# Two layers of attention, gated mixing and routed expert MLPs

A Trainium2 kernel in Tile, and a series of changes to it. Each change is traced through the code, then its result is given.

The kernel runs a 512-token, 1024-wide block in two layers: attention or a gated mixing stage feeds `mix_out`, and `moe` then applies 16 routed experts. In `moe` a Python loop goes through `UNITS[l]`: `gather` collects token rows from `hdr`, `gemm1`, `glu`, `to_hT` and `gemm2` run on the tensor, scalar and vector engines, and `store` writes rows of `ydr` that `collect` and `combine` add to `X`. `gemm2` of a unit runs one trip late through `pend` and `fin`, and tokens beyond an expert's capacity go through up to ten blocks under nested `tc.If` in `more`. Weights are prefetched into the 28 slots of tag `s`, rows into the eight slots of tag `u`, and scratch into the nine slots of tag `t2`. Dependencies between tiles are tracked automatically, and a tile waits for a free slot of its tag at its first write.

## The inputs

The reference program's inputs, by name, type and shape:

~~~text
x: float32 [1, 512, 1024]
c: float32 [1, 1024]
ctx: float32 [1, 256, 1024]
c_ctx: float32 [1024]
w_mod: float32 [2, 1024, 6144]
b_mod: float32 [2, 6144]
ln1_g: float32 [2, 1024]
ln1_b: float32 [2, 1024]
ln2_g: float32 [2, 1024]
ln2_b: float32 [2, 1024]
router_w: float32 [1024, 16]
router_bias: float32 [16]
moe_w1: float32 [2, 16, 1024, 512]
moe_w3: float32 [2, 16, 1024, 512]
moe_w2: float32 [2, 16, 512, 1024]
a_w_qkv: float32 [1, 1024, 1536]
a_w_o: float32 [1, 1024, 1024]
a_sink: float32 [1, 16]
b_w_in: float32 [1, 1024, 2048]
b_b_in: float32 [1, 2048]
b_ln_g: float32 [1, 1024]
b_ln_b: float32 [1, 1024]
b_w_s: float32 [1, 8, 128, 128]
b_b_s: float32 [1, 128, 8]
b_w_out: float32 [1, 1024, 1024]
c_w_in: float32 [0, 1024, 3072]
c_w_conv: float32 [0, 3, 1024]
c_w_out: float32 [0, 1024, 1024]
~~~

## The kernel

This version passes the check below. Parts that the changes do not touch are left out, as marked.

~~~python
import math
from contextlib import ExitStack, contextmanager
import concourse.bass as bass
import concourse.tile as tile
from concourse import mybir
from concourse._compat import with_exitstack
F32 = mybir.dt.float32
F32R = mybir.dt.float32r
BF = mybir.dt.bfloat16
I32 = mybir.dt.int32
AF = mybir.ActivationFunctionType
OP = mybir.AluOpType
AX = mybir.AxisListType
ALPHA = 4.0 ** 0.25
EPS = 1e-5
D = 1024
T = 512
NT = 4
E = 16
NEG = -1.0e30
OOB = 16384.0
NS, NP, NU = 28, 12, 8
LOOK = 25
VIS = ([(-1, 128), (-1, 128), (0, 128), (1, 128), (6, 64), (7, 64), (2, 128), (3, 128), (8, 64), (9, 64), (4, 128),
        (5, 128), (10, 64), (11, 64), (12, 64), (13, 64)],
       [(-1, 128), (-1, 128), (4, 64), (5, 64), (0, 320), (6, 64), (1, 256), (7, 64), (8, 64), (2, 192), (9, 64),
        (3, 128), (10, 64), (11, 64), (12, 64), (13, 64)])
NOV = 10
NR = E - 2
def units_of(l):
    r, row = [], NOV * 128
    for v, (_, cap) in enumerate(VIS[l]):
        for o in range(0, cap, 128):
            r.append((v, o, min(128, cap - o), row))
            row += r[-1][2]
    return r, row
UNITS = [units_of(l)[0] for l in range(2)]
ZR = [units_of(l)[1] - 128 for l in range(2)]
C_ID, C_COS, C_SIN, C_T16, C_PAIR, C_MISC, C_CAP, C_KEEP = 0, 128, 384, 640, 896, 912, 944, 1072
C_MP, C_MN, C_IOTA, C_TRI, C_SEL, C_SELX, C_END = 1072, 1200, 1328, 1456, 1584, 1712, 1840
def make_consts():
    import numpy as np
    a = np.zeros((128, C_END), np.float32)
    i = np.arange(128)
    a[:, C_ID:C_ID + 128] = np.eye(128)
# ... lines 46 to 53 left out
    sgn = np.tile(np.concatenate([-np.ones(16), np.ones(16)]), 2)[None, :]
# ... lines 55 to 79 left out
def hybrid_kernel(ctx: ExitStack, tc: tile.TileContext, A, out):
    nc = tc.nc
    V, SC, PE, GP, SP = nc.vector, nc.scalar, nc.tensor, nc.gpsimd, nc.sync
    cst = ctx.enter_context(tc.tile_pool(name="cst", bufs=1))
    S = ctx.enter_context(tc.tile_pool(name="s", bufs=NS))
    XP = ctx.enter_context(tc.tile_pool(name="xp", bufs=6))
    sm = ctx.enter_context(tc.tile_pool(name="sm", bufs=1))
    ps = ctx.enter_context(tc.tile_pool(name="ps", bufs=2, space=bass.MemoryType.PSUM))
    dr = ctx.enter_context(tc.tile_pool(name="dr", bufs=1, space=bass.MemoryType.DRAM))
    pass
    uid = [0]
    def nid():
        uid[0] += 1
        return uid[0]
    def slot(shape, dt=F32, nm="s"):
        return S.tile(shape, dt, name=f"{nm}{nid()}", tag="s")
    def xslot(shape, dt=F32, nm="x"):
        return XP.tile(shape, dt, name=f"{nm}{nid()}", tag="x")
    def pslot():
        return PP[0].tile([128, 640], F32, name=f"P{nid()}", tag="P")
    def hslot(shape, dt=F32, nm="h"):
        return PP[0].tile(shape, dt, name=f"{nm}{nid()}", tag="h")
    def uslot(shape, dt=F32, nm="u"):
        return PP[0].tile(shape, dt, name=f"{nm}{nid()}", tag="u")
    def psA():
        return ps.tile([128, 1024], F32, name=f"pa{nid()}", tag="A", bufs=2)
    def psB():
        return ps.tile([128, 512], F32, name=f"pb{nid()}", tag="B", bufs=2)
    def psT(dt=F32):
        return ps.tile([128, 512], dt, name=f"pt{nid()}", tag="T", bufs=2)
    def small(shape, dt=F32, nm="m", bufs=2):
        return sm.tile(shape, dt, name=f"{nm}_{nid()}", tag=nm, bufs=bufs)
    def tt2(shape, dt=F32, nm="t"):
        return sm.tile(shape, dt, name=f"{nm}_{nid()}", tag="t2", bufs=9)
# ... lines 114 to 118 left out
    for j in range(48):
        pieces += [("mt", 1, j)]
        if 20 <= j < 20 + 2 * NOV and j % 2:
            pieces += [("zero", (j - 20) // 2)]
    pieces += [("wo", j) for j in range(8)]
    def moe_pieces(l):
        r, us = [], UNITS[l]
        def use(v, js):
            r.extend(p for p in [("moe", l, v, j) for j in js] if p not in r)
        for i, (v, o, n, row) in enumerate(us):
            use(v, range(8))
            if i:
                use(us[i - 1][0], range(8, 12))
            if i == 1:
                use(v, range(8, 12))
        use(us[-1][0], range(8, 12))
        return r
# ... lines 136 to 140 left out
    KSPLIT = ("qkv", "wo", "winv", "winu", "wout")
    raws, pairs, wdma = {}, {}, [None]
    issued, nsplit = [0], [0]
    LS, LR = [4], [8]
    limit = [pos["moe", 0, 2, 0]]
    regs = {}
    def issue(n):
        while issued[0] < min(n, limit[0]):
# ... lines 149 to 154 left out
            if p[0] == "zero":
                with tc.issue_after(wdma[0].ins):
                    SP.dma_start(ydr[p[1] * 128:(p[1] + 1) * 128, :].rearrange("p (a b) -> p a b", b=128),
                                 zero[:, None, :].to_broadcast([128, D // 128, 128]))
# ... lines 159 to 166 left out
            issued[0] += 1
    why = "an expert's number, and a count of blocks that the number of tokens bounds"
    def fetch(l, r, j, t):
        if (l, r) not in regs:
            regs[l, r] = nc.values_load(RT[l]["int"][0:1, r:r + 1], engines=[mybir.EngineType.SP], min_val=0,
                                        max_val=E - 1, skip_runtime_bounds_check_because=why)
        SP.dma_start(t, A["moe"][l, bass.ds(regs[l, r], 1), j].rearrange("a p n -> (a p) n"))
    def split(src):
        hi = slot([128, 1024], F32R, "wh")
        lo = slot([128, 1024], F32R, "wl")
        SC.copy(hi, src)
        V.tensor_sub(lo, src, hi.bitcast(F32))
        return hi, lo
    def ensure_split(n):
        while nsplit[0] < min(n, limit[0]):
            p = pieces[nsplit[0]]
            if p[0] not in KSPLIT:
                if p[0] == "zero":
                    issue(nsplit[0] + 1)
                elif nsplit[0] not in used:
                    return
            else:
                issue(nsplit[0] + 1)
                pairs[p] = split(raws[p])
            nsplit[0] += 1
    used = set()
    def raw(*p):
        i = pos[p]
        used.add(i)
        issue(i + 1)
        return raws[p]
    def hl(*p):
        ensure_split(pos[p] + 1)
        return pairs[p]
    def adv(*p):
        i = pos[p]
        issue(i + 1 + LR[0])
        ensure_split(i + 1 + LS[0])
        issue(i + 1 + LS[0] + LR[0])
    zero = cst.tile([128, 128], F32, name="zero")
    GP.memset(zero, 0.0)
    cols = cst.tile([128, 328], F32, name="cols")
    SP.dma_start(cols, A["cols"])
# ... lines 210 to 217 left out
    cc = cst.tile([128, C_KEEP], F32, name="cc")
    SP.dma_start(cc, A["consts"][:, :C_KEEP])
    issue(10)
    sinkv = cst.tile([128, 16], F32, name="sinkv")
    SP.dma_start(sinkv, A["sink"].to_broadcast([128, 16]))
    rb = cst.tile([128, 16], F32, name="rb")
    SP.dma_start(rb, A["rbias"].to_broadcast([128, 16]))
    onesf = cst.tile([128, 128], F32, name="onesf")
    GP.memset(onesf, 1.0)
    idf = cc[:, C_ID:C_ID + 128]
    cs = cst.tile([128, 8, 32], F32, name="cs")
    SC.activation(cs[:, :, 0:16], cvec[:, 0:8, None].to_broadcast([128, 8, 16]), AF.Silu)
    SC.activation(cs[:, :, 16:32], cvec[:, 8:16, None].to_broadcast([128, 8, 16]), AF.Silu)
    sel2 = cst.tile([128, 2], F32R, name="sel2")
    V.tensor_copy(sel2[:, 0:1], ct[:, C_SEL - C_KEEP:C_SEL - C_KEEP + 1])
    V.tensor_copy(sel2[:, 1:2], ct[:, C_SELX - C_KEEP:C_SELX - C_KEEP + 1])
    idr = cst.tile([128, 128], F32R, name="idr")
    V.tensor_copy(idr, idf)
    idb = cst.tile([128, 128], BF, name="idb")
    V.tensor_copy(idb, idf)
    mk = cst.tile([128, 2, 128], BF, name="mk")
    V.tensor_copy(mk.rearrange("p a b -> p (a b)"), ct[:, C_MP - C_KEEP:C_MP - C_KEEP + 256])
    iotab = cst.tile([128, 128], BF, name="iotab")
    V.tensor_copy(iotab, ct[:, C_IOTA - C_KEEP:C_IOTA - C_KEEP + 128])
    trib = cst.tile([128, 128], BF, name="trib")
    V.tensor_copy(trib, ct[:, C_TRI - C_KEEP:C_TRI - C_KEEP + 128])
    onesb = cst.tile([128, 128], BF, name="onesb")
    V.memset(onesb, 1.0)
    selr = cst.tile([128, 128], F32R, name="selr")
    V.tensor_copy(selr, ct[:, C_SEL - C_KEEP:C_SEL - C_KEEP + 128])
    nsink = cst.tile([128, 16], F32, name="nsink")
    V.tensor_scalar(nsink, sinkv, -1.0, None, op0=OP.mult)
    aux = cst.tile([128, 4, 4], BF, name="aux")
    GP.memset(aux, 0.0)
    V.tensor_copy(aux[:, :, 0], cc[:, C_MISC:C_MISC + 1].to_broadcast([128, 4]))
    V.tensor_copy(aux[:, :, 1], cc[:, C_MISC + 1:C_MISC + 5])
    GP.memset(aux[:, :, 2], 1.0)
    mdr = dr.tile([8, D], F32, name="mdr")
    hdr = dr.tile([T, D], F32, name="hdr")
    ydr = dr.tile([max(ZR) + 1, D], F32, name="ydr")
    for z in ZR:
        SP.dma_start(ydr[z:z + 1, :].rearrange("o (a b) -> (o a) b", b=128), zero[0:8, :])
    mcol = cst.tile([128, 16, 2], F32, name="mcol")
    mv = [cst.tile([128, 48], F32, name=f"mv{l}") for l in range(2)]
# ... lines 262 to 290 left out
    def gemt(l, j):
# ... lines 292 to 294 left out
        else:
            GP.tensor_mul(w, w, srow[0])
            SC.activation(w, w, AF.Identity, accum_out=mv[l][:, j:j + 1])
        adv("mt", l, j)
# ... lines 299 to 311 left out
    def load_row(ap, nm="row", alloc=slot, q=SC):
        t = alloc([128, D], F32, nm)
        q.dma_start(t, ap.to_broadcast([128, D]))
        return t
# ... lines 316 to 322 left out
    def hsplit(src, hi, lo, k, col, n):
        g, b = mcol[:, 8 + k, col:col + 1], mcol[:, k, col:col + 1]
        tmp = tt2([128, 512], F32, "ht")[:, :n]
        V.tensor_scalar(tmp, src, g, b, op0=OP.mult, op1=OP.add)
        SC.activation(hi, src, AF.Identity, bias=b, scale=g)
        V.tensor_sub(lo, tmp, hi.bitcast(F32))
    cT, hT = {}, {}
    att = ExitStack()
    PP = [att.enter_context(tc.tile_pool(name="ph", bufs=8))]
# ... lines 332 to 347 left out
    def proj(p, h, i, w, c):
        r = slice(i * 128, (i + 1) * 128)
        for j in range(4):
            wh, wl = hl(w, 4 * c + j)
            for kk in range(2):
                k = 2 * j + kk
                hh, hlo = h[k]
                o = slice(kk * 512, kk * 512 + 512)
                PE.matmul(p, hh[:, r], wh[:, o], start=(k == 0), stop=False)
                PE.matmul(p, hh[:, r], wl[:, o], start=False, stop=False)
                PE.matmul(p, hlo[:, r], wh[:, o], start=False, stop=(k == 7))
    def rope(p, t, nh):
# ... lines 360 to 379 left out
    def flush():
        while todo:
            todo.pop(0)()
# ... lines 383 to 397 left out
        def tail():
            for s, src in ((0, kh), (1, kl)):
                pt = psT(F32R)
                for g in range(4):
                    PE.transpose(pt[:, g * 128:(g + 1) * 128], src[:, g].rearrange("p a d -> p (a d)"), idr)
                pv = pt.bitcast(F32).rearrange("p (g n) -> p g n", g=4)
                cp = SC.copy if s == 0 else V.tensor_copy
                if i < 4:
                    for b in range(2):
                        cp(kT[s][b][:, :, i * 128:(i + 1) * 128], pv[:, 2 * b:2 * b + 2])
                else:
                    cp(kTc[s][:, :, (i - 4) * 128:(i - 3) * 128], pv)
# ... lines 410 to 414 left out
    def gem(n):
        for _ in range(n):
            if nmod[0] < 96:
                gemt(nmod[0] // 48, nmod[0] % 48)
                nmod[0] += 1
# ... lines 420 to 431 left out
        def tail():
            for s in range(2):
                pt = psT(F32R)
                for h in range(4):
                    PE.transpose(pt[:, h * 128:(h + 1) * 128], qbs[s][:, h].rearrange("p a d -> p (a d)"), idr)
                (SC.copy if s == 0 else V.tensor_copy)(qT[c, t][:, s * 4:s * 4 + 4, :],
                                                       pt.bitcast(F32).rearrange("p (g n) -> p g n", g=4))
# ... lines 439 to 445 left out
    OT = {}
    LR[0] = 6
    def att_unit(t, p, prev):
# ... lines 449 to 452 left out
        P = {}
# ... lines 454 to 482 left out
    def att_pv(t, p, P, kbs, es):
        po = psB()
        dg = [tt2([128, 4, 128], F32, "dg") for _ in range(2)]
        for a in range(2):
            GP.tensor_tensor(dg[a], idf[:, None, :].to_broadcast([128, 4, 128]),
                             es[:, a * 4:a * 4 + 4, None].to_broadcast([128, 4, 128]), op=OP.mult)
        nb = len(kbs)
        late = []
        for i, kb in enumerate(kbs):
# ... lines 492 to 499 left out
            def mm(i=i, kb=kb, tl=tl):
                for a in range(2):
                    g = 2 * p + a
                    PE.matmul(po[a * 64:(a + 1) * 64, :], Vt[kb // 3][:, kb % 3, g * 64:(g + 1) * 64], tl[:, a, :],
                              start=(i == 0), stop=(i == nb - 1), skip_group_check=True)
            if late:
                late.pop()()
# ... lines 507 to 520 left out
    PP[0] = att.enter_context(tc.tile_pool(name="pp", bufs=NP))
# ... lines 522 to 531 left out
    PP[0] = ctx.enter_context(tc.tile_pool(name="pu", bufs=NU))
    def ln_stats(z, w):
        st = small([128, 2, 6], F32, w + "st")
        for i in range(2):
            V.bn_stats(st[:, i, :], z[:, i * 512:(i + 1) * 512])
        return ln_rstd(st, w)
    def ln_rstd(st, w):
        mv = small([128, 2], F32, w + "mv")
        V.bn_aggr(mv, st)
        v = small([128, 3], F32, w + "nv")
        V.tensor_scalar(v[:, 0:1], mv[:, 1:2], EPS, None, op0=OP.add)
        y = newton([v[:, i:i + 1] for i in range(3)], w)
        nmr = small([128, 1], F32, w + "nm")
        V.scalar_tensor_tensor(nmr, mv[:, 0:1], -1.0, y, op0=OP.mult, op1=OP.mult)
        return y, nmr
    @contextmanager
    def in_order(*engines):
        traced = nc.cur_bb.bb.instructions
        n = len(traced)
        yield
        before = {}
        for i in traced[n:]:
            for e in engines:
                if i.engine == e.engine:
                    if e in before:
                        tc.add_manual_dep(i, before[e].name, mybir.DependencyInfo(
                            mybir.DependencyClass.NoSync, mybir.DependencyReason.DATA), reason="order")
                    before[e] = i
    def last_norm(l, X, py, gf):
        R = RT[l]
# ... lines 562 to 568 left out
        def rows(t, u, y):
            for n in range(2):
                PE.matmul(o[t][n], R["oT"][n * 64:n * 64 + 64, u, t * 128:(t + 1) * 128], y[n * 64:n * 64 + 64, :],
                          start=(u == 0), stop=(u == 1))
        for t in range(4):
            rows(t, 0, R["yp"])
        def add(t, n):
            ns = slice(n * 512, n * 512 + 512)
            V.scalar_tensor_tensor(X[t][:, ns], o[t][n], 1.0, X[t][:, ns], op0=OP.mult, op1=OP.add,
                                   accum_out=s[:, t, n:n + 1])
        def mean(t):
            V.tensor_scalar(nmu[:, t:t + 1], s[:, t, 0:1], s[:, t, 1:2], -1.0 / D, op0=OP.add, op1=OP.mult)
            for n in range(2):
                j = tt2([128, 512], F32, "sq")
                SC.activation(j, X[t][:, n * 512:n * 512 + 512], AF.Square, bias=nmu[:, t:t + 1],
                              accum_out=q[:, t, n:n + 1])
        def var(t):
            w = v[t // 2][:, 0, t % 2:t % 2 + 1]
            V.tensor_scalar(w, q[:, t, 0:1], q[:, t, 1:2], 1.0 / D, op0=OP.add, op1=OP.mult)
            V.tensor_scalar(w, w, EPS, None, op0=OP.add)
        def norm(i):
            var(2 * i)
            var(2 * i + 1)
            y = newton([v[i][:, k] for k in range(3)], "x", 2)
            nmr = small([128, 2], F32, "xm")
            V.tensor_mul(nmr, nmu[:, 2 * i:2 * i + 2], y)
            return y, nmr
        with in_order(PE, V, SC):
            V.scalar_tensor_tensor(ys, py, R["gs"][:, 1:2], gf, op0=OP.mult, op1=OP.mult)
            for t in range(4):
                rows(t, 1, ys)
# ... lines 600 to 622 left out
    RT = {}
    NG = [ZR[l] // 128 + 1 - NOV for l in range(2)]
    def ln1_rows(l):
        ga = load_row(mdr[l * 4:l * 4 + 1, :], alloc=uslot)
        G = load_row(mdr[l * 4 + 2:l * 4 + 3, :], alloc=uslot)
        B = load_row(mdr[l * 4 + 1:l * 4 + 2, :], alloc=uslot)
        g1 = load_row(A["ln1_g"][l:l + 1, :], alloc=uslot)
        b1 = load_row(A["ln1_b"][l:l + 1, :], alloc=uslot)
        t = uslot([128, D], F32, "row")
        GP.tensor_mul(t, G, b1)
        GP.tensor_add(B, B, t)
        V.tensor_mul(G, G, g1)
        SC.mul(g1, g1, ALPHA)
        SC.mul(b1, b1, ALPHA)
        gc = small([128, 8], F32, "gc", 1)
        bc = small([128, 8], F32, "bc", 1)
# ... lines 639 to 649 left out
        R = {}
# ... lines 651 to 659 left out
        RT[l] = R
        return ga, g1, b1, G, B
    def out_half(l, name, n, lh, x, ga, t, lg):
        p = psA()[:, 0:512]
# ... lines 664 to 675 left out
        def logits():
            pt = psT()
            for k in range(4):
                PE.transpose(pt[:, k * 128:(k + 1) * 128], x[:, n * 512 + k * 128:n * 512 + (k + 1) * 128], idf)
            zt = tt2([128, 512], F32, "zt")
            SC.copy(zt, pt)
            for k in range(4):
                PE.matmul(lg[:, t * 16:(t + 1) * 16], zt[:, k * 128:(k + 1) * 128], RT[l]["rwg"][:, n * 4 + k, :],
                          start=(t + n + k == 0), stop=(n + k == 4), skip_group_check=True)
        return logits
    def route(l, s):
        R = RT[l]
# ... lines 688 to 691 left out
        def order(v, n, r, a, b):
            vj = v[:, :, None, :].to_broadcast([128, n, 4, 4])
            vi = v[:, :, :, None].to_broadcast([128, n, 4, 4])
            V.tensor_tensor(a, vj, vi, op=OP.is_equal)
            V.tensor_tensor(a, a, pair[:, None, :, :].to_broadcast([128, n, 4, 4]), op=OP.mult)
            V.tensor_tensor(b, vj, vi, op=OP.is_gt)
            V.tensor_add(a, a, b)
            V.tensor_reduce(r, a, axis=AX.X, op=OP.add)
# ... lines 700 to 720 left out
    def plan(l):
        R = RT[l]
        iota = cc[:, C_MISC + 8:C_MISC + 8 + NR]
        pp = psB()[:, :16]
        for t in range(4):
            PE.matmul(pp, onesb, R["sel"][:, t, :], start=(t == 0), stop=(t == 3))
        cu = small([128, NR], F32, "pcu", 1)
        V.scalar_tensor_tensor(cu, pp[:, 2:], 16.0, iota, op0=OP.mult, op1=OP.subtract)
        a = tt2([128, NR, NR], F32, "pa")
        V.tensor_tensor(a, cu[:, None, :].to_broadcast([128, NR, NR]), cu[:, :, None].to_broadcast([128, NR, NR]),
                        op=OP.is_gt)
        rk = small([128, NR], F32, "prk", 1)
        V.tensor_reduce(rk, a, axis=AX.X, op=OP.add)
        pm = R["pm"] = small([128, NR, NR], F32, "ppm", 1)
        V.tensor_tensor(pm, rk[:, None, :].to_broadcast([128, NR, NR]), iota[:, :, None].to_broadcast([128, NR, NR]),
                        op=OP.is_equal)
        q = tt2([128, NR, NR], F32, "pq")
        V.tensor_tensor(q, pm, cc[:, None, C_MISC + 10:C_MISC + 10 + NR].to_broadcast([128, NR, NR]), op=OP.mult)
        eb = small([128, NR], F32, "peb", 1)
        V.tensor_reduce(eb, q, axis=AX.X, op=OP.add)
        R["int"] = small([128, NR + 1], I32, "pint", 1)
        V.tensor_copy(R["int"][:, 0:NR], eb)
        con = cc[:, C_CAP + 64 * l:C_CAP + 64 * l + 32].rearrange("p (a e) -> p a e", a=2)
        cb = R["cb"] = small([128, 2, 16], F32, "pcb", 1)
        V.tensor_copy(cb[:, :, 0:2], con[:, :, 0:2])
        q = tt2([128, 2, NR, NR], F32, "pq")
        V.tensor_tensor(q, pm.rearrange("p r e -> p e r")[:, None].to_broadcast([128, 2, NR, NR]),
                        con[:, :, None, 2:].to_broadcast([128, 2, NR, NR]), op=OP.mult)
        V.tensor_reduce(cb[:, :, 2:], q, axis=AX.X, op=OP.add)
        ov = small([128, 16], F32, "pov", 1)
        V.tensor_tensor(ov, pp, cb[:, 0, :], op=OP.subtract)
        nb = R["nb"] = small([128, 16], F32, "pnb", 1)
        V.tensor_scalar(nb, ov, 0.5, None, op0=OP.is_gt)
        for lim in (128.5, 256.5):
            V.scalar_tensor_tensor(nb, ov, lim, nb, op0=OP.is_gt, op1=OP.add)
        no = small([128, 1], F32, "pno", 1)
        V.tensor_reduce(no, nb, axis=AX.X, op=OP.add)
        V.tensor_copy(R["int"][:, NR:], no)
        def places():
            kr = R["kr"] = small([128, 4, 16], F32, "pkr", 1)
            V.tensor_copy(kr[:, :, 0:2], R["key"][:, :, 0:2])
            for i in range(2):
                ts = slice(2 * i, 2 * i + 2)
                q = tt2([128, 2, NR, NR], F32, "pq")
                V.tensor_tensor(q, R["key"][:, ts, None, 2:].to_broadcast([128, 2, NR, NR]),
                                pm[:, None].to_broadcast([128, 2, NR, NR]), op=OP.mult)
                V.tensor_reduce(kr[:, ts, 2:], q, axis=AX.X, op=OP.add)
        def rows():
            def al(x):
                return x[:, None, :].to_broadcast([128, 4, 16])
            cum = R["cum"] = small([128, 16], F32, "pcm", 1)
            q = tt2([128, 16, 16], F32, "pq")
            V.tensor_tensor(q, cc[:, C_T16:C_T16 + 256].rearrange("p (a b) -> p a b", a=16),
                            nb[:, None, :].to_broadcast([128, 16, 16]), op=OP.mult)
            V.tensor_reduce(cum, q, axis=AX.X, op=OP.add)
            dl = small([128, 16], F32, "pdl", 1)
            V.tensor_sub(dl, cum, nb)
            V.scalar_tensor_tensor(dl, dl, 128.0, cb[:, 0, :], op0=OP.mult, op1=OP.subtract)
            V.tensor_sub(dl, dl, cb[:, 1, :])
            m = small([128, 4, 16], F32, "pm", 1)
            V.tensor_tensor(m, R["key"], al(cb[:, 0, :]), op=OP.is_ge)
            V.tensor_tensor(m, m, al(dl), op=OP.mult)
            Q = small([128, 4, 16], F32, "pQ", 1)
            V.tensor_tensor(Q, R["key"], al(cb[:, 1, :]), op=OP.add)
            V.tensor_add(Q, Q, m)
            V.scalar_tensor_tensor(Q, Q, 4096.0, R["sel"], op0=OP.add, op1=OP.mult)
            ab = small([128, 2, 4], F32, "pab", 1)
            V.tensor_reduce(ab[:, 0, :], Q, axis=AX.X, op=OP.max)
            V.tensor_reduce(ab[:, 1, :], Q, axis=AX.X, op=OP.add)
            V.tensor_sub(ab[:, 1, :], ab[:, 1, :], ab[:, 0, :])
            is_a = R["isa"] = small([128, 4, 16], F32, "pia", 1)
            V.tensor_tensor(is_a, Q, ab[:, 0, :, None].to_broadcast([128, 4, 16]), op=OP.is_equal)
            V.tensor_scalar(ab, ab, -4096.0, None, op0=OP.add)
            mv_ = small([128, 2, 4], F32, "pmv", 1)
            V.tensor_scalar(mv_, ab, ZR[l] - 0.5, None, op0=OP.is_lt)
            V.scalar_tensor_tensor(mv_, ab, -float(ZR[l]), mv_, op0=OP.add, op1=OP.mult)
            R["row"] = small([128, 2, 4], I32, "prow", 1)
            V.tensor_scalar(R["row"], mv_, float(ZR[l]), None, op0=OP.add)
        def gates():
# ... lines 800 to 811 left out
            for u in range(2):
                q = tt2([128, 4, NR], F32, "pq")
                r = VIS[l][u - 2][0]
                V.tensor_tensor(q, g[:, :, 2:], pm[:, None, r, :].to_broadcast([128, 4, NR]), op=OP.mult)
                V.tensor_reduce(R["gl"][:, u, :], q, axis=AX.X, op=OP.add)
        return places, rows, gates
    def tokens(gi, hot, n):
        p = psB()
        for i in range(n):
            for t in range(4):
                oh = small([128, 128], BF, "oh", 6)
                hot(oh, i, t)
                PE.matmul(p[:, i * 4:i * 4 + 4], oh, aux[:, t, :], start=(i == 0 and t == 0), stop=(t == 3),
                          skip_group_check=True)
        r = small([128, NOV, 4], F32, "sr")[:, :n]
        V.tensor_copy(r.rearrange("p a b -> p (a b)"), p[:, :n * 4])
        ix = small([128, NOV], F32, "six")[:, :n]
        iv = small([128, NOV], F32, "siv")[:, :n]
        V.scalar_tensor_tensor(ix, r[:, :, 1], 128.0, r[:, :, 0], op0=OP.mult, op1=OP.add)
        V.tensor_scalar(iv, r[:, :, 2], -OOB, OOB, op0=OP.mult, op1=OP.add)
        V.tensor_add(gi, ix, iv)
    def slots(l, g0, g1):
        R = RT[l]
        def hot(oh, i, t):
            for v, o, n, row in UNITS[l]:
                c = row - (NOV + g0 + i) * 128
                if 0 <= c < 128:
                    k = R["key"][:, t, v:v + 1] if v < 2 else R["kr"][:, t, VIS[l][v][0] + 2:VIS[l][v][0] + 3]
                    V.tensor_scalar(oh[:, c:c + n], iotab[:, :n], k, -float(o), op0=OP.subtract, op1=OP.is_equal)
        tokens(R["gi"][:, g0:g1], hot, g1 - g0)
    last = [None]
    def gather(gi, xg=None):
        if xg is None:
            xg = uslot([128, D], F32, "xg")
        GP.memset(xg, 0.0)
        last[0] = GP.indirect_dma_start(out=xg, out_offset=None, in_=hdr,
                                        in_offset=bass.IndirectOffsetOnAxis(ap=gi, axis=0),
                                        bounds_check=T - 1, oob_is_err=False)
        return xg
    def to_xT(xg, xt=None):
        xt = xt or uslot([128, 8, 128], F32, "xt")
        for a in range(2):
            pt = psT()
            for k in range(4):
                c = (a * 4 + k) * 128
                PE.transpose(pt[:, k * 128:(k + 1) * 128], xg[:, c:c + 128], idf)
            (SC.copy if a else V.tensor_copy)(xt[:, a * 4:a * 4 + 4, :], pt.rearrange("p (k n) -> p k n", k=4))
        return xt
    def gemm1(n, xt, c, get, adv):
        p = psA() if n == 128 else psB()
        for k in range(8):
            w = get(k)
            for h in range(2):
                o = p[:, h * 512:h * 512 + 512] if n == 128 else p[h * 64:h * 64 + 64, :]
                PE.matmul(o.rearrange("p (m c) -> p m c", m=2), xt[:, k, c:c + n],
                          w.rearrange("p (m h c) -> p h m c", m=2, h=2)[:, h], start=(k == 0), stop=(k == 7),
                          skip_group_check=True)
            adv()
        return p
    def glu(n, p, s=None):
        m = n // 64
        s = s or tt2([128, m, 256], F32, "si")
        pv = p.rearrange("p (h c) -> p h c", h=m)
        SC.activation(s, pv[:, :, :256], AF.Silu)
        V.tensor_mul(s, s, pv[:, :, 256:])
        return s
    def to_hT(n, s, hh=None):
        pt = psT()
        m = n // 32
        sv = s.rearrange("p h c -> p (h c)")
        for k in range(m):
            PE.transpose(pt[:, k * 128:(k + 1) * 128], sv[:, k * 128:(k + 1) * 128], idf)
        hh = hh or tt2([128, m * 128], F32, "hh")
        SC.copy(hh, pt[:, :m * 128])
        if n == 128:
            return [hh[:, f * 128:(f + 1) * 128] for f in range(4)]
        return [hh[:, f % 2 * 128 + f // 2 * 64:f % 2 * 128 + f // 2 * 64 + 64] for f in range(4)]
    def gemm2(n, ht, get, adv):
        py = psA() if n == 128 else psB()
        for f in range(4):
            w = get(8 + f)
            for h in range(2):
                o = py[:, h * 512:h * 512 + 512] if n == 128 else py[h * 64:h * 64 + 64, :]
                PE.matmul(o, ht[f], w[:, h * 512:h * 512 + 512], start=(f == 0), stop=(f == 3), skip_group_check=True)
            adv()
        return py
    def store(n, row, py, gf, ys=None):
        ys = ys or uslot([128, n * 8], F32, "ys")
        V.tensor_mul(ys, py, gf[n])
        if n == 128:
            GP.dma_start(ydr[row:row + 128, :], ys)
        else:
            for h in range(2):
                GP.dma_start(ydr[row:row + 64, h * 512:h * 512 + 512], ys[h * 64:h * 64 + 64, :])
    def last_slots(l):
        R = RT[l]
# ... lines 908 to 923 left out
    def collect(l, a, alloc):
        R = RT[l]
        for t in range(4):
            R["y", t, a] = alloc([128, D], F32, "y")
            GP.indirect_dma_start(out=R["y", t, a], out_offset=None, in_=ydr[:ZR[l] + 1, :],
                                  in_offset=bass.IndirectOffsetOnAxis(ap=R["row"][:, a, t:t + 1], axis=0),
                                  bounds_check=ZR[l], oob_is_err=False)
    def combine(l, a, X):
        R = RT[l]
        for t in range(4):
            V.scalar_tensor_tensor(X[t], R["y", t, a], R["g"][:, a, t:t + 1], X[t], op0=OP.mult, op1=OP.add)
    def moe(l, rest, X):
        R = RT[l]
        gfr = mdr[l * 4 + 3:l * 4 + 4, :]
        gf = {128: load_row(gfr, alloc=xslot), 64: xslot([128, 512], F32, "gfh")}
        for h in range(2):
            SC.dma_start(gf[64][h * 64:h * 64 + 64, :], gfr[:, h * 512:h * 512 + 512].to_broadcast([64, 512]))
        xg = {}
        for g in range(2):
            slots(l, g, g + 1)
            xg[g] = gather(R["gi"][:, g:g + 1])
        places, rows, gates = plan(l)
        rest(0, 4)
        first = pos["moe", l, 0, 0]
        limit[0] = len(pieces) if l else pos["winu", 0]
        done = [0]
        units = UNITS[l]
        n = len(units)
        xt = {0: to_xT(xg[0])}
        pend = None
        def stage(i):
            v = units[i][0]
            lastuse = i + 1 == n or units[i + 1][0] != v
            def adv():
                if lastuse:
                    done[0] += 1
                    issue(first + done[0] + LOOK)
            return lambda j: raw("moe", l, v, j), adv
        def fin():
            i, ht = pend
            py = gemm2(units[i][2], ht, *stage(i))
            if i < n - 2:
                store(units[i][2], units[i][3], py, gf)
            elif i == n - 2:
                R["yp"] = slot([128, 512], F32, "ys")
                V.scalar_tensor_tensor(R["yp"], py, R["gs"][:, 0:1], gf[64], op0=OP.mult, op1=OP.mult)
            return py
        for i, (v, o, m, row) in enumerate(units):
            g, c = row // 128 - NOV, row % 128
            p = gemm1(m, xt[g], c, *stage(i))
            s = glu(m, p)
            if i == 0:
                places()
                slots(l, 2, 4)
                rows()
            if c == 0 and g + 2 < NG[l]:
                xg[g + 2] = gather(R["gi"][:, g + 2:g + 3])
            if c + m == 128 and g + 1 < NG[l]:
                xt[g + 1] = to_xT(xg[g + 1])
                if i and g + 3 < NG[l]:
                    slots(l, g + 3, g + 4)
            if i == n // 2:
                gates()
            if i == n - 4:
                last_slots(l)
            if pend:
                fin()
            if i == n - 2:
                collect(l, 1, uslot)
                collect(l, 0, slot)
            if i == n - 1:
                combine(l, 1, X)
            pend = (i, to_hT(m, s))
            if i == 3:
                more(l, gf)
        py = fin()
        combine(l, 0, X)
        limit[0] = len(pieces) if l else pos["moe", 1, 2, 0]
        return py, gf[64]
    def more(l, gf):
        R = RT[l]
        nb, cb = R["nb"], R["cb"]
        n = nc.values_load(R["int"][0:1, NR:], min_val=0, max_val=NOV, skip_runtime_bounds_check_because=why)
        ys = uslot([128, D], F32, "ys")
        xg = uslot([128, D], F32, "xg")
        xt = uslot([128, 8, 128], F32, "xt")
        pre = [slot([128, 1024], F32, "over") for _ in range(3)]
        e16 = cc[:, C_MISC + 8:C_MISC + 8 + NOV]
        cum, sh = small([128, 16], F32, "oc", 1), [128, NOV, 16]
        one, eo = small(sh, F32, "oo", 1), small([128, NOV], F32, "oe", 1)
        ko, off = small([128, 4, NOV], F32, "ok", 1), small([128, 16], F32, "of", 1)
        oi, oj = small([128, NOV], I32, "oi", 1), small([128, NOV], I32, "oj", 1)
        def lists():
            buf = tt2([128, 256], F32, "pq").rearrange("p (a b) -> p a b", b=16)
            q = buf
            V.tensor_tensor(q, cc[:, C_T16:C_T16 + 256].rearrange("p (a b) -> p a b", a=16),
                            nb[:, None, :].to_broadcast([128, 16, 16]), op=OP.mult)
            V.tensor_reduce(cum, q, axis=AX.X, op=OP.add)
            q = buf[:, :NOV, :]
            V.tensor_tensor(q, cum[:, None, :].to_broadcast(sh), e16[:, :, None].to_broadcast(sh), op=OP.is_le)
            V.tensor_reduce(eo, q, axis=AX.X, op=OP.add)
            V.tensor_scalar(eo, eo, 15.0, None, op0=OP.min)
            V.tensor_copy(oi, eo)
            V.tensor_tensor(one, eo[:, :, None].to_broadcast(sh),
                            cc[:, None, C_MISC + 8:C_MISC + 24].to_broadcast(sh), op=OP.is_equal)
            V.tensor_sub(off, cum, nb)
            V.scalar_tensor_tensor(off, off, -128.0, cb[:, 0, :], op0=OP.mult, op1=OP.add)
            q = buf[:, :NOV, :]
            V.tensor_tensor(q, one, off[:, None, :].to_broadcast(sh), op=OP.mult)
            V.tensor_reduce(eo, q, axis=AX.X, op=OP.add)
            V.scalar_tensor_tensor(eo, e16, 128.0, eo, op0=OP.mult, op1=OP.add)
            for t in range(4):
                q = buf[:, :NOV, :]
                V.tensor_tensor(q, one, R["key"][:, t, None, :].to_broadcast(sh), op=OP.mult)
                V.tensor_reduce(ko[:, t, :], q, axis=AX.X, op=OP.add)
            V.tensor_tensor(ko, ko, eo[:, None, :].to_broadcast([128, 4, NOV]), op=OP.subtract)
            def hot(oh, i, t):
                V.tensor_scalar(oh, iotab, ko[:, t, i:i + 1], None, op0=OP.is_equal)
            tokens(oj, hot, NOV)
        def block(i):
            gather(oj[:, i:i + 1], xg)
            e = nc.values_load(oi[0:1, i:i + 1], engines=[mybir.EngineType.SP], min_val=0, max_val=E - 1,
                               skip_runtime_bounds_check_because=why)
            src = A["moe"][l, bass.ds(e, 1)].rearrange("a j p n -> (a j) p n")
            def get(j):
                SP.dma_start(pre[j % 3], src[j])
                return pre[j % 3]
            to_xT(xg, xt)
            s = glu(128, gemm1(128, xt, 0, get, lambda: None), si)
            py = gemm2(128, to_hT(128, s, hh), get, lambda: None)
            store(128, i * 128, py, gf, ys)
        si, hh = tt2([128, 2, 256], F32, "si"), tt2([128, 512], F32, "hh")
        with tc.If(n > 0):
            lists()
            block(0)
            for i in range(1, NOV):
                with tc.If(n > i):
                    block(i)
    def mix_out(l, name, X, lh):
        ga, g1, b1, G, B = ln1_rows(l)
        for j in range(8):
            hl(name, j)
        LS[0], LR[0] = 0, 8
        s = small([128, 4, 16], F32, "rs", 1)
        lg = psB()[:, 0:64]
        st = small([128, 4, 2, 6], F32, "ast", 1)
        for n in range(2):
            for t in range(4):
                f = out_half(l, name, n, lh, X[t], ga, t, lg)
                V.bn_stats(st[:, t, n, :], X[t][:, n * 512:(n + 1) * 512])
                f()
                if n:
                    x = X[t]
                    rstd, nmr = ln_rstd(st[:, t], "a")
                    def sig(t=t, rstd=rstd, nmr=nmr):
                        R = RT[l]
                        u = small([128, 16], F32, "ru")
                        V.scalar_tensor_tensor(u, R["se"], nmr, R["be"], op0=OP.mult, op1=OP.add)
                        V.scalar_tensor_tensor(u, lg[:, t * 16:(t + 1) * 16], rstd, u, op0=OP.mult, op1=OP.add)
                        SC.activation(s[:, t, :], u, AF.Sigmoid)
                    sig()
                    SC.activation(x, x, AF.Identity, bias=nmr, scale=rstd)
                    def to_h(t=t, x=x):
                        h = uslot([128, D], F32, "h")
                        for ns in [slice(0, 1024)] if t < 3 else [slice(0, 512), slice(512, 1024)]:
                            V.tensor_mul(h[:, ns], x[:, ns], G[:, ns])
                            (V if t == 3 else GP).tensor_add(h[:, ns], h[:, ns], B[:, ns])
                        SC.dma_start(hdr[t * 128:(t + 1) * 128, :], h)
                    if t < 3:
                        to_h()
            adv(name, 4 * n + 3)
        issue(pos["moe", l, 2, 0])
        RT[l]["s"] = s
        route(l, s)
        to_h()
        def rest(t0, t1):
            for t in range(t0, t1):
                V.tensor_mul(X[t], X[t], g1)
                V.tensor_add(X[t], X[t], b1)
        return rest
    X0 = [xslot([128, D], F32, "x") for _ in range(4)]
    for t in range(4):
        SC.dma_start(X0[t], A["x"][t])
    rest = mix_out(0, "wo", X0, lambda t, c, s: OT[t, c // 4][:, s, (c % 4) * 128:(c % 4 + 1) * 128])
    py, gf = moe(0, rest, X0)
    binv = load_row(A["binv"], alloc=uslot)
    X = X0
    lg2 = load_row(A["ln2_g"][0:1, :], alloc=uslot)
    lb2 = load_row(A["ln2_b"][0:1, :], alloc=uslot)
    for j in range(4):
        hl("winv", j)
    gc = small([128, 8], F32, "gc2", 1)
    bc = small([128, 8], F32, "bc2", 1)
    V.tensor_mul(gc, mv[1][:, 8:16], lncol[:, 0, 2, :])
    V.tensor_mul(bc, mv[1][:, 8:16], lncol[:, 0, 3, :])
    V.tensor_add(bc, bc, mv[1][:, 0:8])
    gT = [(slot([128, 2, 512], F32R, "gh"), slot([128, 2, 512], F32R, "gl")) for _ in range(4)]
    gk = {k: (gT[k // 2][0][:, k % 2, :], gT[k // 2][1][:, k % 2, :]) for k in range(8)}
    vv = [slot([128, D], F32, "v") for t in range(4)]
    def pre(t):
        x = X[t]
        ts = slice(t * 128, (t + 1) * 128)
        for a in range(2):
# ... lines 1127 to 1138 left out
            for b in range(2):
# ... lines 1140 to 1142 left out
                f = V.tensor_sub(lo[:, :, ts], tv, hi[:, :, ts].bitcast(F32))
        GP.tensor_mul(x, x, lg2)
        GP.tensor_add(x, x, lb2)
        return f
    def vhalf(t, n):
        ns = slice(n * 512, n * 512 + 512)
        p = psB()
        proj(p, gk, t, "winv", n)
        v = vv[t][:, ns]
        V.tensor_add(v, p, binv[:, ns])
        SC.activation(v, v, AF.Gelu_apprx_tanh)
    def vnorm(t):
        v = vv[t]
        rstd, nmr = ln_stats(v, "c")
        SC.activation(v, v, AF.Identity, bias=nmr, scale=rstd)
    for t, (y, nmr) in zip((0, 2), last_norm(0, X, py, gf)):
        for i in range(2):
            SC.activation(X[t + i], X[t + i], AF.Identity, bias=nmr[:, i:i + 1], scale=y[:, i:i + 1])
    with in_order(V, SC):
        pre(0)
        pre(1)
# ... lines 1164 to 1187 left out
    for f in range(8):
# ... lines 1189 to 1210 left out
        gated.append(gp)
    rest = mix_out(1, "wout", X, lambda t, c, s: gated[c][:, s, t * 128:(t + 1) * 128])
    py, gf = moe(1, rest, X)
    g2 = load_row(A["ln2_g"][1:2, :])
    b2 = load_row(A["ln2_b"][1:2, :])
    for t, (y, nmr) in zip((0, 2), last_norm(1, X, py, gf)):
        for i in range(2):
            x = X[t + i]
            SC.activation(x, x, AF.Identity, bias=nmr[:, i:i + 1], scale=y[:, i:i + 1])
            V.tensor_mul(x, x, g2)
            (GP if t == 0 else V).tensor_add(x, x, b2)
            SP.dma_start(out[0, (t + i) * 128:(t + i + 1) * 128, :], x)
def host_arrays(inputs):
# ... lines 1224 to 1262 left out
def kernel(**inputs):
    import concourse.bacc as _bacc
    from concourse.bass_utils import run_bass_kernel_spmd as _run
    nc = _bacc.Bacc("TRN2", target_bir_lowering=False, num_devices=1)
    arrays = host_arrays(inputs)
    A = {k: nc.dram_tensor("in_" + k, a.shape, mybir.dt.from_np(a.dtype), kind="ExternalInput").ap()
         for k, a in arrays.items()}
    out = nc.dram_tensor("out_x", (1, T, D), F32, kind="ExternalOutput").ap()
    with tile.TileContext(nc, schedule_with_timeline_sim=True) as tc:
        hybrid_kernel(tc, A, out)
    r = _run(nc, [{"in_" + k: a for k, a in arrays.items()}], core_ids=[0])
    return r.results[0]["out_x"]
~~~

## The check

Each version is built for the chip and then run in the instruction-level simulator with its race detector on. The run must end, and the outputs must be finite and agree with the reference within bounds. A version can fail by a data race (a PSUM bank conflict among them), a semaphore race, a deadlock, NaN or inf, wrong values, a read of memory that it has not written, or a refusal by the build. The simulator fills memory that was never written with NaN and refuses most reads of bytes that still belong to an earlier tile. Tile gives a tile its slot at its first write; tiles of one tag take their slots in the order in which the code first writes them, while other ready work may be reordered; a deadlock over slots is found when the kernel is built.

## Change 1, to the kernel above

~~~diff
--- before.py
+++ after.py
@@ -1028,12 +1028,12 @@
                             cc[:, None, C_MISC + 8:C_MISC + 24].to_broadcast(sh), op=OP.is_equal)
             V.tensor_sub(off, cum, nb)
             V.scalar_tensor_tensor(off, off, -128.0, cb[:, 0, :], op0=OP.mult, op1=OP.add)
-            q = buf[:, :NOV, :]
+            q = tt2(sh, F32, "pq")
             V.tensor_tensor(q, one, off[:, None, :].to_broadcast(sh), op=OP.mult)
             V.tensor_reduce(eo, q, axis=AX.X, op=OP.add)
             V.scalar_tensor_tensor(eo, e16, 128.0, eo, op0=OP.mult, op1=OP.add)
             for t in range(4):
-                q = buf[:, :NOV, :]
+                q = tt2(sh, F32, "pq")
                 V.tensor_tensor(q, one, R["key"][:, t, None, :].to_broadcast(sh), op=OP.mult)
                 V.tensor_reduce(ko[:, t, :], q, axis=AX.X, op=OP.add)
             V.tensor_tensor(ko, ko, eo[:, None, :].to_broadcast([128, 4, NOV]), op=OP.subtract)
~~~

In `lists()` inside `more`, the product with `off` and the four products of the key loop each go to a fresh `tt2` tile instead of the view `buf[:, :NOV, :]`. Two things are to be checked: whether the nine slots of tag `t2` serve these tiles beside `si`, `hh` and the pending `hh` of `moe`, and whether each `q` is fully written before `tensor_reduce` reads it.

The body of `with tc.If(n > 0):` first writes `buf`, the product with `off` and four key products: six `t2` tiles. `si` and `hh` are created before the block, but their first writes are the `SC.activation` in `glu` and the `SC.copy` in `to_hT` inside `block(0)`, and all ten blocks share them: two more. A conditional block is scheduled as one unit, so these eight slots must be free when it starts.

Outside it, `pend = (i, to_hT(m, s))` at unit 3 leaves one `hh` unread. Unit 3's `si` is released by its transposes and unit 2's `hh` by `fin()`. Eight and one are nine, which is `bufs=9`.

Each new `q` has the shape `sh`, [128, 10, 16]. `V.tensor_tensor` writes all 160 columns, with no slice taken, and the `V.tensor_reduce` after it reads the same range and leaves ten sums in `eo` or `ko[:, t, :]`. The tracked dependency on `q` orders each pair, so no unwritten byte is read.

Verdict: it passes the check.

Result: the version passed the check.

## Change 2, on top of change 1

~~~diff
--- before.py
+++ after.py
@@ -868,20 +868,20 @@
                           skip_group_check=True)
             adv()
         return p
-    def glu(n, p, s=None):
+    def glu(n, p):
         m = n // 64
-        s = s or tt2([128, m, 256], F32, "si")
+        s = tt2([128, m, 256], F32, "si")
         pv = p.rearrange("p (h c) -> p h c", h=m)
         SC.activation(s, pv[:, :, :256], AF.Silu)
         V.tensor_mul(s, s, pv[:, :, 256:])
         return s
-    def to_hT(n, s, hh=None):
+    def to_hT(n, s):
         pt = psT()
         m = n // 32
         sv = s.rearrange("p h c -> p (h c)")
         for k in range(m):
             PE.transpose(pt[:, k * 128:(k + 1) * 128], sv[:, k * 128:(k + 1) * 128], idf)
-        hh = hh or tt2([128, m * 128], F32, "hh")
+        hh = tt2([128, m * 128], F32, "hh")
         SC.copy(hh, pt[:, :m * 128])
         if n == 128:
             return [hh[:, f * 128:(f + 1) * 128] for f in range(4)]
@@ -1014,12 +1014,11 @@
         ko, off = small([128, 4, NOV], F32, "ok", 1), small([128, 16], F32, "of", 1)
         oi, oj = small([128, NOV], I32, "oi", 1), small([128, NOV], I32, "oj", 1)
         def lists():
-            buf = tt2([128, 256], F32, "pq").rearrange("p (a b) -> p a b", b=16)
-            q = buf
+            q = tt2([128, 16, 16], F32, "pq")
             V.tensor_tensor(q, cc[:, C_T16:C_T16 + 256].rearrange("p (a b) -> p a b", a=16),
                             nb[:, None, :].to_broadcast([128, 16, 16]), op=OP.mult)
             V.tensor_reduce(cum, q, axis=AX.X, op=OP.add)
-            q = buf[:, :NOV, :]
+            q = tt2(sh, F32, "pq")
             V.tensor_tensor(q, cum[:, None, :].to_broadcast(sh), e16[:, :, None].to_broadcast(sh), op=OP.is_le)
             V.tensor_reduce(eo, q, axis=AX.X, op=OP.add)
             V.tensor_scalar(eo, eo, 15.0, None, op0=OP.min)
@@ -1049,10 +1048,9 @@
                 SP.dma_start(pre[j % 3], src[j])
                 return pre[j % 3]
             to_xT(xg, xt)
-            s = glu(128, gemm1(128, xt, 0, get, lambda: None), si)
-            py = gemm2(128, to_hT(128, s, hh), get, lambda: None)
+            s = glu(128, gemm1(128, xt, 0, get, lambda: None))
+            py = gemm2(128, to_hT(128, s), get, lambda: None)
             store(128, i * 128, py, gf, ys)
-        si, hh = tt2([128, 2, 256], F32, "si"), tt2([128, 512], F32, "hh")
         with tc.If(n > 0):
             lists()
             block(0)
~~~

`glu` and `to_hT` lose their optional output tiles and always allocate, `more` drops `si` and `hh`, and `lists()` replaces `buf` with fresh `tt2` tiles. Two things are to be checked: whether `t2` slots taken inside the nested `tc.If` blocks come free for each later `block` while the pending `hh` is held, and whether every caller of `glu` and `to_hT` fits the shorter signatures.

`lists()` now writes seven `t2` tiles: the [128, 16, 16] product, the `OP.is_le` result, the product with `off` and four key products. `block(0)` adds an `si` and an `hh`, which makes nine, and the nine nested blocks add eighteen. All of them lie in the body of `with tc.If(n > 0):`, which starts as one unit and needs every slot of the tag that its body uses, here all nine.

At `i == 3`, `pend = (i, to_hT(m, s))` has just filled unit 3's `hh`, so eight are free. That `hh` is released by `gemm2` in the `fin()` of trip 4. Unit 3 of layer 0 has `n == 128`, so its `py` is a `psA()` tile. The blocks' `psA()` tiles come earlier in the code, and tiles of one tag are first written in code order, so this `py` waits for the block. The block waits for `hh`, `hh` for `gemm2`, and `gemm2` for the block.

The printed callers pass `glu` and `to_hT` two arguments each, so the signatures fit. The build stops on the circle.

Verdict: it deadlocks.

Result: the version deadlocked.

~~~text
DeadlockException: Deadlock detected!
Tile pcb_1704_7596 (needed by I-7597, InstTensorCopy from kernel.py::745) is waiting for a slot of tag 'pcb' of pool 'sm' (bufs=1); all of that tag's slots are held by pcb_792_3498.
Tile row1676_7522 (needed by I-7523, InstDMACopy from kernel.py::314) is waiting for a slot of tag 'x' of pool 'xp' (bufs=6); all of that tag's slots are held by gfh765_3426, row764_3424, x639_2832, x640_2833, x641_2834, x642_2835.
Tile ohf_1294_5670 (needed by I-5671, InstTensorScalarPtr from kernel.py::916) is waiting for a slot of tag 'ohf' of pool 'sm' (bufs=2); all of that tag's slots are held by ohf_1292_5662, ohf_1293_5666.
[cut]
~~~

## Change 3, on top of change 1

~~~diff
--- before.py
+++ after.py
@@ -756,6 +756,7 @@
         no = small([128, 1], F32, "pno", 1)
         V.tensor_reduce(no, nb, axis=AX.X, op=OP.add)
         V.tensor_copy(R["int"][:, NR:], no)
+        R["n"] = nc.values_load(R["int"][0:1, NR:], min_val=0, max_val=NOV, skip_runtime_bounds_check_because=why)
         def places():
             kr = R["kr"] = small([128, 4, 16], F32, "pkr", 1)
             V.tensor_copy(kr[:, :, 0:2], R["key"][:, :, 0:2])
@@ -863,25 +864,24 @@
             w = get(k)
             for h in range(2):
                 o = p[:, h * 512:h * 512 + 512] if n == 128 else p[h * 64:h * 64 + 64, :]
-                PE.matmul(o.rearrange("p (m c) -> p m c", m=2), xt[:, k, c:c + n],
-                          w.rearrange("p (m h c) -> p h m c", m=2, h=2)[:, h], start=(k == 0), stop=(k == 7),
+                PE.matmul(o, xt[:, k, c:c + n], w[:, h * 512:h * 512 + 512], start=(k == 0), stop=(k == 7),
                           skip_group_check=True)
             adv()
         return p
-    def glu(n, p, s=None):
+    def glu(n, p):
         m = n // 64
-        s = s or tt2([128, m, 256], F32, "si")
+        s = tt2([128, m, 256], F32, "si")
         pv = p.rearrange("p (h c) -> p h c", h=m)
         SC.activation(s, pv[:, :, :256], AF.Silu)
         V.tensor_mul(s, s, pv[:, :, 256:])
         return s
-    def to_hT(n, s, hh=None):
+    def to_hT(n, s):
         pt = psT()
         m = n // 32
         sv = s.rearrange("p h c -> p (h c)")
         for k in range(m):
             PE.transpose(pt[:, k * 128:(k + 1) * 128], sv[:, k * 128:(k + 1) * 128], idf)
-        hh = hh or tt2([128, m * 128], F32, "hh")
+        hh = tt2([128, m * 128], F32, "hh")
         SC.copy(hh, pt[:, :m * 128])
         if n == 128:
             return [hh[:, f * 128:(f + 1) * 128] for f in range(4)]
@@ -943,7 +943,9 @@
             slots(l, g, g + 1)
             xg[g] = gather(R["gi"][:, g:g + 1])
         places, rows, gates = plan(l)
-        rest(0, 4)
+        with tc.issue_after(last[0].ins):
+            rest(0, 2)
+        more(l, gf)
         first = pos["moe", l, 0, 0]
         limit[0] = len(pieces) if l else pos["winu", 0]
         done = [0]
@@ -978,6 +980,9 @@
                 rows()
             if c == 0 and g + 2 < NG[l]:
                 xg[g + 2] = gather(R["gi"][:, g + 2:g + 3])
+                if i == 0:
+                    with tc.issue_after(last[0].ins):
+                        rest(2, 4)
             if c + m == 128 and g + 1 < NG[l]:
                 xt[g + 1] = to_xT(xg[g + 1])
                 if i and g + 3 < NG[l]:
@@ -994,16 +999,13 @@
             if i == n - 1:
                 combine(l, 1, X)
             pend = (i, to_hT(m, s))
-            if i == 3:
-                more(l, gf)
         py = fin()
         combine(l, 0, X)
         limit[0] = len(pieces) if l else pos["moe", 1, 2, 0]
         return py, gf[64]
     def more(l, gf):
         R = RT[l]
-        nb, cb = R["nb"], R["cb"]
-        n = nc.values_load(R["int"][0:1, NR:], min_val=0, max_val=NOV, skip_runtime_bounds_check_because=why)
+        n, nb, cb = R["n"], R["nb"], R["cb"]
         ys = uslot([128, D], F32, "ys")
         xg = uslot([128, D], F32, "xg")
         xt = uslot([128, 8, 128], F32, "xt")
@@ -1014,12 +1016,11 @@
         ko, off = small([128, 4, NOV], F32, "ok", 1), small([128, 16], F32, "of", 1)
         oi, oj = small([128, NOV], I32, "oi", 1), small([128, NOV], I32, "oj", 1)
         def lists():
-            buf = tt2([128, 256], F32, "pq").rearrange("p (a b) -> p a b", b=16)
-            q = buf
+            q = tt2([128, 16, 16], F32, "pq")
             V.tensor_tensor(q, cc[:, C_T16:C_T16 + 256].rearrange("p (a b) -> p a b", a=16),
                             nb[:, None, :].to_broadcast([128, 16, 16]), op=OP.mult)
             V.tensor_reduce(cum, q, axis=AX.X, op=OP.add)
-            q = buf[:, :NOV, :]
+            q = tt2(sh, F32, "pq")
             V.tensor_tensor(q, cum[:, None, :].to_broadcast(sh), e16[:, :, None].to_broadcast(sh), op=OP.is_le)
             V.tensor_reduce(eo, q, axis=AX.X, op=OP.add)
             V.tensor_scalar(eo, eo, 15.0, None, op0=OP.min)
@@ -1049,10 +1050,9 @@
                 SP.dma_start(pre[j % 3], src[j])
                 return pre[j % 3]
             to_xT(xg, xt)
-            s = glu(128, gemm1(128, xt, 0, get, lambda: None), si)
-            py = gemm2(128, to_hT(128, s, hh), get, lambda: None)
+            s = glu(128, gemm1(128, xt, 0, get, lambda: None))
+            py = gemm2(128, to_hT(128, s), get, lambda: None)
             store(128, i * 128, py, gf, ys)
-        si, hh = tt2([128, 2, 256], F32, "si"), tt2([128, 512], F32, "hh")
         with tc.If(n > 0):
             lists()
             block(0)
@@ -1098,8 +1098,8 @@
         to_h()
         def rest(t0, t1):
             for t in range(t0, t1):
-                V.tensor_mul(X[t], X[t], g1)
-                V.tensor_add(X[t], X[t], b1)
+                GP.tensor_mul(X[t], X[t], g1)
+                GP.tensor_add(X[t], X[t], b1)
         return rest
     X0 = [xslot([128, D], F32, "x") for _ in range(4)]
     for t in range(4):
~~~

`more` moves ahead of the unit loop, its count is loaded in `plan`, `rest` runs on `GP` in two calls, scratch tiles become fresh, and `gemm1` reads contiguous halves of `w`. Two things are to be checked: whether `more`'s tiles find slots in tags `s` and `u` beside prefetched weights, `g1` and `b1`, and whether `gemm1`'s column order in `p` matches the pairing in `glu`.

`more` is called while `limit[0]` still ends at `pos["moe", l, 2, 0]`. `moe_pieces` places 8 + 8 + 4 + 4 = 24 pieces of visits 0 and 1 ahead of that position, and three `pre` tiles make 27 of the 28 slots of tag `s`. In tag `u`, `g1` and `b1` wait for `rest(2, 4)`, `xg[0]` and `xg[1]` are gathered, and `ys`, `xg` and `xt` make seven of eight. No unit has left a pending `hh`, so `t2` is free too. The slots suffice.

Call the four 256-column quarters of `w` Q0 to Q3. The `"p (m h c) -> p h m c"` view gave half 0 of `p` the quarters Q0 and Q2, and half 1 the quarters Q1 and Q3. `glu` multiplies Silu of `pv[:, :, :256]` by `pv[:, :, 256:]`, which pairs Q0 with Q2 and Q1 with Q3.

`w[:, h * 512:h * 512 + 512]` gives half 0 Q0 and Q1, and half 1 Q2 and Q3. The weights and the pairing in `glu` are unchanged, so it forms Silu(Q0)·Q1 and Silu(Q2)·Q3. Shapes still match, nothing is refused, and all 512 hidden features of each expert are products of the wrong columns.

Verdict: it gives wrong values.

Result: the version gave wrong values.

~~~text
output 0 (1, 512, 1024): relative error 1.255e-01 (under 2e-2 is asked for); farthest at (0, 281, 67): -4.223792552947998 for -5.50605583190918
~~~

## Change 4, on top of change 1

~~~diff
--- before.py
+++ after.py
@@ -1028,7 +1028,7 @@
                             cc[:, None, C_MISC + 8:C_MISC + 24].to_broadcast(sh), op=OP.is_equal)
             V.tensor_sub(off, cum, nb)
             V.scalar_tensor_tensor(off, off, -128.0, cb[:, 0, :], op0=OP.mult, op1=OP.add)
-            q = tt2(sh, F32, "pq")
+            q = buf[:, :NOV, :]
             V.tensor_tensor(q, one, off[:, None, :].to_broadcast(sh), op=OP.mult)
             V.tensor_reduce(eo, q, axis=AX.X, op=OP.add)
             V.scalar_tensor_tensor(eo, e16, 128.0, eo, op0=OP.mult, op1=OP.add)
@@ -1049,10 +1049,9 @@
                 SP.dma_start(pre[j % 3], src[j])
                 return pre[j % 3]
             to_xT(xg, xt)
-            s = glu(128, gemm1(128, xt, 0, get, lambda: None), si)
-            py = gemm2(128, to_hT(128, s, hh), get, lambda: None)
+            s = glu(128, gemm1(128, xt, 0, get, lambda: None))
+            py = gemm2(128, to_hT(128, s), get, lambda: None)
             store(128, i * 128, py, gf, ys)
-        si, hh = tt2([128, 2, 256], F32, "si"), tt2([128, 512], F32, "hh")
         with tc.If(n > 0):
             lists()
             block(0)
~~~

`block` now calls `glu` and `to_hT` without the shared `si` and `hh`, which are removed, and the product with `off` returns to `buf` while the key loop keeps fresh `tt2` tiles. Two things are to be checked: whether tag `t2` yields a slot for every tile of the nested `block` calls, and whether `buf`'s earlier contents are reduced before the product with `off` overwrites them.

`lists()` writes five `t2` tiles: `buf`, which again takes the product with `off`, and four key products. Each `block` now creates its own `si` and `hh` through the defaults of `glu` and `to_hT`. `block(0)` brings the count to seven, `block(1)` to nine, and ten blocks to 25. The nested blocks belong to the body of `with tc.If(n > 0):`, which starts as one unit, so it needs all nine slots of the tag free.

One is taken: at `i == 3`, `pend = (i, to_hT(m, s))` holds unit 3's `hh`. Its reader is `gemm2` in the `fin()` of trip 4. In layer 0 that unit has 128 rows, so `py` is a `psA()` tile, and it follows the blocks' `psA()` tiles in the first-write order of tag `A`. The block waits for the ninth `t2` slot, the slot for `gemm2`, and `gemm2` for the block.

`buf` itself is in order: the `OP.is_le` result is reduced into `eo` before the product with `off` overwrites it, and the tracked read keeps that order. The circle over `t2` still ends the build.

Verdict: it deadlocks.

Result: the version deadlocked.

~~~text
DeadlockException: Deadlock detected!
Tile pcb_1702_7594 (needed by I-7595, InstTensorCopy from kernel.py::745) is waiting for a slot of tag 'pcb' of pool 'sm' (bufs=1); all of that tag's slots are held by pcb_792_3498.
Tile row1674_7520 (needed by I-7521, InstDMACopy from kernel.py::314) is waiting for a slot of tag 'x' of pool 'xp' (bufs=6); all of that tag's slots are held by gfh765_3426, row764_3424, x639_2832, x640_2833, x641_2834, x642_2835.
Tile ohf_1292_5668 (needed by I-5669, InstTensorScalarPtr from kernel.py::916) is waiting for a slot of tag 'ohf' of pool 'sm' (bufs=2); all of that tag's slots are held by ohf_1290_5660, ohf_1291_5664.
[cut]
~~~

## Change 5, on top of change 1

~~~diff
--- before.py
+++ after.py
@@ -756,6 +756,7 @@
         no = small([128, 1], F32, "pno", 1)
         V.tensor_reduce(no, nb, axis=AX.X, op=OP.add)
         V.tensor_copy(R["int"][:, NR:], no)
+        R["n"] = nc.values_load(R["int"][0:1, NR:], min_val=0, max_val=NOV, skip_runtime_bounds_check_because=why)
         def places():
             kr = R["kr"] = small([128, 4, 16], F32, "pkr", 1)
             V.tensor_copy(kr[:, :, 0:2], R["key"][:, :, 0:2])
@@ -868,20 +869,20 @@
                           skip_group_check=True)
             adv()
         return p
-    def glu(n, p, s=None):
+    def glu(n, p):
         m = n // 64
-        s = s or tt2([128, m, 256], F32, "si")
+        s = tt2([128, m, 256], F32, "si")
         pv = p.rearrange("p (h c) -> p h c", h=m)
         SC.activation(s, pv[:, :, :256], AF.Silu)
         V.tensor_mul(s, s, pv[:, :, 256:])
         return s
-    def to_hT(n, s, hh=None):
+    def to_hT(n, s):
         pt = psT()
         m = n // 32
         sv = s.rearrange("p h c -> p (h c)")
         for k in range(m):
             PE.transpose(pt[:, k * 128:(k + 1) * 128], sv[:, k * 128:(k + 1) * 128], idf)
-        hh = hh or tt2([128, m * 128], F32, "hh")
+        hh = tt2([128, m * 128], F32, "hh")
         SC.copy(hh, pt[:, :m * 128])
         if n == 128:
             return [hh[:, f * 128:(f + 1) * 128] for f in range(4)]
@@ -943,7 +944,9 @@
             slots(l, g, g + 1)
             xg[g] = gather(R["gi"][:, g:g + 1])
         places, rows, gates = plan(l)
-        rest(0, 4)
+        with tc.issue_after(last[0].ins):
+            rest(0, 2)
+        more(l, gf)
         first = pos["moe", l, 0, 0]
         limit[0] = len(pieces) if l else pos["winu", 0]
         done = [0]
@@ -994,16 +997,13 @@
             if i == n - 1:
                 combine(l, 1, X)
             pend = (i, to_hT(m, s))
-            if i == 3:
-                more(l, gf)
         py = fin()
         combine(l, 0, X)
         limit[0] = len(pieces) if l else pos["moe", 1, 2, 0]
         return py, gf[64]
     def more(l, gf):
         R = RT[l]
-        nb, cb = R["nb"], R["cb"]
-        n = nc.values_load(R["int"][0:1, NR:], min_val=0, max_val=NOV, skip_runtime_bounds_check_because=why)
+        n, nb, cb = R["n"], R["nb"], R["cb"]
         ys = uslot([128, D], F32, "ys")
         xg = uslot([128, D], F32, "xg")
         xt = uslot([128, 8, 128], F32, "xt")
@@ -1014,12 +1014,11 @@
         ko, off = small([128, 4, NOV], F32, "ok", 1), small([128, 16], F32, "of", 1)
         oi, oj = small([128, NOV], I32, "oi", 1), small([128, NOV], I32, "oj", 1)
         def lists():
-            buf = tt2([128, 256], F32, "pq").rearrange("p (a b) -> p a b", b=16)
-            q = buf
+            q = tt2([128, 16, 16], F32, "pq")
             V.tensor_tensor(q, cc[:, C_T16:C_T16 + 256].rearrange("p (a b) -> p a b", a=16),
                             nb[:, None, :].to_broadcast([128, 16, 16]), op=OP.mult)
             V.tensor_reduce(cum, q, axis=AX.X, op=OP.add)
-            q = buf[:, :NOV, :]
+            q = tt2(sh, F32, "pq")
             V.tensor_tensor(q, cum[:, None, :].to_broadcast(sh), e16[:, :, None].to_broadcast(sh), op=OP.is_le)
             V.tensor_reduce(eo, q, axis=AX.X, op=OP.add)
             V.tensor_scalar(eo, eo, 15.0, None, op0=OP.min)
@@ -1049,10 +1048,9 @@
                 SP.dma_start(pre[j % 3], src[j])
                 return pre[j % 3]
             to_xT(xg, xt)
-            s = glu(128, gemm1(128, xt, 0, get, lambda: None), si)
-            py = gemm2(128, to_hT(128, s, hh), get, lambda: None)
+            s = glu(128, gemm1(128, xt, 0, get, lambda: None))
+            py = gemm2(128, to_hT(128, s), get, lambda: None)
             store(128, i * 128, py, gf, ys)
-        si, hh = tt2([128, 2, 256], F32, "si"), tt2([128, 512], F32, "hh")
         with tc.If(n > 0):
             lists()
             block(0)
@@ -1098,8 +1096,8 @@
         to_h()
         def rest(t0, t1):
             for t in range(t0, t1):
-                V.tensor_mul(X[t], X[t], g1)
-                V.tensor_add(X[t], X[t], b1)
+                GP.tensor_mul(X[t], X[t], g1)
+                GP.tensor_add(X[t], X[t], b1)
         return rest
     X0 = [xslot([128, D], F32, "x") for _ in range(4)]
     for t in range(4):
~~~

`more` moves ahead of the unit loop with its count loaded in `plan`, scratch tiles become fresh `tt2` tiles, and `rest`, now on `GP`, is called as `rest(0, 2)` under `issue_after`. Two things are to be checked: whether `more`'s tiles find slots in tags `s` and `u` at its new place, and whether all four tiles of `X` receive `g1` and `b1` before `combine`.

At the new place `limit[0]` is still `pos["moe", l, 2, 0]`, with 8 + 8 + 4 + 4 = 24 expert pieces ahead of it. With the three `pre` tiles that is 27 of the 28 slots of tag `s`. Tag `u` holds `xg[0]` and `xg[1]`, and `ys`, `xg` and `xt` make five; counting `g1` and `b1` as well gives seven of eight. No `hh` is pending before the unit loop, so all nine `t2` slots are open to the conditional body. The move finds its slots.

`rest(t0, t1)` loops over `range(t0, t1)`, multiplying `X[t]` by `g1` and adding `b1`. `moe` had called `rest(0, 4)`; its only call is now `rest(0, 2)`, which reaches `X[0]` and `X[1]`.

`X[2]` and `X[3]`, tokens 256 to 511, reach `combine` without the factor `ALPHA` times `ln1_g` and without `ALPHA` times `ln1_b`. `combine` adds the gated expert rows to this unscaled residual, so the ratio of residual to expert output is off by about 1.41 times the gain. The later normalization cannot restore that ratio, and in both layers these tokens come out wrong.

Verdict: it gives wrong values.

Result: the version gave wrong values.

~~~text
output 0 (1, 512, 1024): relative error 4.292e-02 (under 2e-2 is asked for); farthest at (0, 257, 450): -1.1089675426483154 for -0.31815293431282043
~~~
